# A change to a kernel

A Trainium2 kernel in Tile. Each change is traced through the code before it is run; then its result is given, and at the end why.

## The inputs

From the reference program:

~~~python
D_MODEL = 1024
BATCH = 1
SEQ = 1024
DEPTH = 2
GRID_W = 64
CTX_LEN = 256
N_EVEN = (DEPTH + 1) // 2
N_ODD = DEPTH // 2
D_FF = 4 * D_MODEL
N_MOD = 6
EPS = 1e-6
F32 = jnp.float32
MLA_HEADS = 8
MLA_NOPE = 64
MLA_ROPE = 32
MLA_V = 64
MLA_QK = MLA_NOPE + MLA_ROPE
MLA_Q_RANK = 3 * D_MODEL // 8
MLA_KV_RANK = D_MODEL // 4
ROPE_THETA = 10000.0
Q_BLOCK = 128
GLA_HEADS = 4
GLA_DK = 64
GLA_DV = 128
GLA_GATE_RANK = 16
GLA_GATE_NORM = 16.0
GLA_CHUNK = 64
GDN_HEADS = 8
GDN_DK = 64
GDN_DV = 128
GDN_CONV = 3
GDN_CHUNK = 64
EVEN_SPLITS = (MLA_Q_RANK, MLA_KV_RANK, MLA_ROPE,
               GLA_HEADS * GLA_DK, GLA_HEADS * GLA_DK, GLA_HEADS * GLA_DV, GLA_HEADS * GLA_DV,
               2 * GLA_GATE_RANK)
EVEN_IN = 2240
MIX_WIDTH = MLA_HEADS * MLA_V + GLA_HEADS * GLA_DV
GDN_QKV = 2 * GDN_HEADS * GDN_DK + GDN_HEADS * GDN_DV
ODD_SPLITS = (GDN_QKV, GDN_HEADS * GDN_DV, 2 * GDN_HEADS, 2 * GDN_HEADS)
ODD_IN = 3104
GDN_WIDTH = GDN_HEADS * GDN_DV
def setup_inputs(seed: int = 0) -> dict:
    key = jax.random.key(seed)
    ks = iter(jax.random.split(key, 40))
    nrm = lambda shape, scale: jax.random.normal(next(ks), shape, F32) * scale
    gain = lambda shape: 1.0 + 0.05 * jax.random.normal(next(ks), shape, F32)
    d = D_MODEL
    dt = jnp.exp(jax.random.uniform(next(ks), (N_ODD, 2, GDN_HEADS), F32, np.log(1e-3), np.log(1e-1)))
    return {
        "x": nrm((BATCH, SEQ, d), 1.0),
        "c": nrm((BATCH, d), 1.0),
        "ctx": nrm((BATCH, CTX_LEN, d), 1.0),
        "c_ctx": nrm((d,), 1.0),
        "ada_w": nrm((DEPTH, d, N_MOD * d), 0.5 * d ** -0.5),
        "ada_b": nrm((DEPTH, N_MOD * d), 0.02),
        "norm1_w": gain((DEPTH, d)),
        "norm2_w": gain((DEPTH, d)),
        "mlp_w1": nrm((DEPTH, d, D_FF), d ** -0.5),
        "mlp_w2": nrm((DEPTH, D_FF, d), D_FF ** -0.5),
        "even_w_in": nrm((N_EVEN, d, EVEN_IN), d ** -0.5),
        "mla_q_norm": gain((N_EVEN, MLA_Q_RANK)),
        "mla_w_uq": nrm((N_EVEN, MLA_Q_RANK, MLA_HEADS * MLA_QK), MLA_Q_RANK ** -0.5),
        "mla_kv_norm": gain((N_EVEN, MLA_KV_RANK)),
        "mla_w_ukv": nrm((N_EVEN, MLA_KV_RANK, MLA_HEADS * (MLA_NOPE + MLA_V)), MLA_KV_RANK ** -0.5),
        "gla_gate_up": nrm((N_EVEN, 2, GLA_GATE_RANK, GLA_HEADS * GLA_DK), GLA_GATE_RANK ** -0.5),
        "gla_gate_bias": nrm((N_EVEN, 2, GLA_HEADS * GLA_DK), 0.1),
        "gla_o_norm": gain((N_EVEN, GLA_DV)),
        "even_w_out": nrm((N_EVEN, MIX_WIDTH, d), MIX_WIDTH ** -0.5),
        "gdn_w_in": nrm((N_ODD, d, ODD_IN), d ** -0.5),
        "gdn_conv_w": nrm((N_ODD, GDN_CONV, GDN_QKV), GDN_CONV ** -0.5),
        "gdn_a_log": jnp.log(jax.random.uniform(next(ks), (N_ODD, 2, GDN_HEADS), F32, 1.0, 16.0)),
        "gdn_dt_bias": dt + jnp.log(-jnp.expm1(-dt)),
        "gdn_o_norm": gain((N_ODD, GDN_DV)),
        "gdn_w_out": nrm((N_ODD, GDN_WIDTH, d), GDN_WIDTH ** -0.5),
        "final_norm": gain((d,)),
    }
def setup_inputs(seed=0):
    import zlib
    import numpy as np
    out = dict(_drawn_inputs(seed))
    spreads = {}
    factors = {'ctx': 2.806,
     'c_ctx': 2.895,
     'mla_q_norm': 8.0,
     'mla_w_uq': 3.226,
     'mla_kv_norm': 8.0,
     'gla_gate_bias': 8.0,
     'gla_o_norm': 7.385,
     'gdn_o_norm': 27.253,
     'norm2_w': 3.581}
    for name, (base, spread) in spreads.items():
        noise = np.random.default_rng([zlib.crc32(name.encode()), seed]).standard_normal(out[name].shape)
        drawn = base * np.exp(spread * noise) if base else spread * noise
        out[name] = jnp.asarray(drawn.astype(out[name].dtype))
    for name, factor in factors.items():
        out[name] = (out[name] * factor).astype(out[name].dtype)
    return out
~~~

## The kernel

This version passes the check below. Parts that the changes do not touch are left out, as marked.

~~~python
from contextlib import ExitStack
import numpy as np
import concourse.bass as bass
import concourse.tile as tile
from concourse import mybir
from concourse._compat import with_exitstack
F32 = mybir.dt.float32
F32R = mybir.dt.float32r
I32 = mybir.dt.int32
AF = mybir.ActivationFunctionType
ALU = mybir.AluOpType
AX = mybir.AxisListType
PSUM = bass.MemoryType.PSUM
DRAM = bass.MemoryType.DRAM
D = 1024
KD = D // 128
LAT = 1024
CTX = 256
T = LAT + CTX
NT = T // 128
# ... lines 21 to 24 left out
BLOCKS = [(0, 512), (512, 512), (1024, 256)]
# ... lines 26 to 28 left out
def hybrid_backbone(ctx: ExitStack, tc: tile.TileContext, a, out, taps=None):
    nc = tc.nc
    taps = taps or {}
    V, S, G, PE = nc.vector, nc.scalar, nc.gpsimd, nc.tensor
    def pool(stack, name, bufs=1, **kw):
        return stack.enter_context(tc.tile_pool(name=name, bufs=bufs, reuse_waits="tile", **kw))
# ... lines 35 to 42 left out
    def after(ins, prev):
        if prev is not None:
            tc.add_manual_dep(ins.ins, prev.ins.name,
                              mybir.DependencyInfo(mybir.DependencyClass.NoSync, mybir.DependencyReason.DATA), reason="order")
        return ins
# ... lines 48 to 73 left out
    def lane(gen, weight=1.0, front=False):
        lanes.insert(0 if front else len(lanes), (gen, weight))
        return gen
    cc = const.tile([128, KD, 2], F32, name="cc")
    nc.sync.dma_start(out=cc, in_=a["cc"])
    ident = const.tile([128, 128], F32, name="ident")
# ... lines 80 to 87 left out
    S.activation(out=sc, in_=cc, func=AF.Silu)
# ... lines 89 to 92 left out
    def ada_lane(l, mods, cols, wpool, accpool, ppool, ptag, wait=1):
        nj = cols // 128
        for m in mods:
            for u in range(m * D // cols, (m + 1) * D // cols):
# ... lines 97 to 106 left out
                for _ in range(wait):
                    yield None
                pt = ppool.tile([128, nj, 2], F32, name="adat", tag=ptag)
                for j in range(nj):
                    for c in range(2):
                        PE.matmul(pt[:, j, c:c + 1], acc[c][:, j * 128:(j + 1) * 128], ones, start=True, stop=True)
                us = slice(u * nj, (u + 1) * nj)
                V.tensor_tensor(out=mod[l][:, us, :], in0=pt, in1=adab[:, l, us].unsqueeze(2).to_broadcast([128, nj, 2]), op=ALU.add)
# ... lines 115 to 117 left out
    def ada_first(m, half, wpool, ypool, ppool):
        u = 2 * m + half
        py = ppool.tile([128, 512], F32, name="py", tag="q")
# ... lines 121 to 125 left out
        V.tensor_copy(out=y[:2], in_=py[:2])
        pt = ppool.tile([128, 4, 2], F32, name="adat", tag="q")
        for j in range(4):
            PE.matmul(pt[:, j, :], y[:2, j * 128:(j + 1) * 128], ident[:2, :2], start=True, stop=True)
        us = slice(u * 4, u * 4 + 4)
        V.tensor_tensor(out=mod[0][:, us, :], in0=pt, in1=adab[:, 0, us].unsqueeze(2).to_broadcast([128, 4, 2]), op=ALU.add)
        if m == 1:
            ada_scales(0, 0, slice(4 * half, 4 * half + 4))
    def ada_scales(l, which, ks=slice(0, KD)):
# ... lines 135 to 138 left out
    def split(src, hi, lo, lo_eng, hi_scale=None):
        if hi_scale is None:
            S.copy(out=hi, in_=src)
# ... lines 142 to 144 left out
    def load_w(src, wp, n=1024, wbufs=None, eng=None, sp=None):
        st = (sp or wp).tile([128, n], F32, name="wst", tag="wst", **({"bufs": wbufs} if wbufs else {}))
        nc.sync.dma_start(out=st, in_=src)
        hi = wp.tile([128, n], F32R, name="whi", tag="whi")
# ... lines 149 to 151 left out
    def mm3(ps, hi_w, lo_w, hi_x, lo_x, first, last):
        PE.matmul(ps, hi_w, hi_x, start=first, stop=False)
        PE.matmul(ps, hi_w, lo_x, start=False, stop=False)
        PE.matmul(ps, lo_w, hi_x, start=False, stop=last)
# ... lines 156 to 165 left out
    def rsqrt_small(p, ssq, n, dim, gain=1.0):
        m, m2, t, y = (p.tile([128, n], F32, name=x, tag=x) for x in ("rs_m", "rs_m2", "rs_t", "rs_y"))
        s0 = p.tile([128, n], I32, name="rs_s", tag="rs_s")
        g2 = gain * gain
        V.tensor_scalar(out=m, in0=ssq, scalar1=-0.5 / (dim * g2), scalar2=-0.5 * EPS / g2, op0=ALU.mult, op1=ALU.add)
        V.tensor_scalar(out=s0, in0=m.bitcast(I32), scalar1=-0.5, scalar2=1597463007.0 - 2.0 ** 22 - 2.0 ** 30, op0=ALU.mult, op1=ALU.add)
        V.tensor_scalar(out=m2, in0=m, scalar1=3.375, scalar2=None, op0=ALU.mult)
        r = s0.bitcast(F32)
        V.tensor_tensor(out=t, in0=r, in1=r, op=ALU.mult)
        V.tensor_tensor(out=t, in0=t, in1=m, op=ALU.mult)
        V.scalar_tensor_tensor(out=t, in0=t, scalar=5.0 / 3.0, in1=t, op0=ALU.add, op1=ALU.mult)
        V.scalar_tensor_tensor(out=y, in0=t, scalar=1.25, in1=r, op0=ALU.add, op1=ALU.mult)
        V.tensor_tensor(out=t, in0=y, in1=y, op=ALU.mult)
        V.tensor_tensor(out=t, in0=t, in1=m2, op=ALU.mult)
        V.scalar_tensor_tensor(out=y, in0=t, scalar=2.25, in1=y, op0=ALU.add, op1=ALU.mult)
        return y
    def rsqrt_pool(p, ssq, n, dim):
        m, t, u, y = (p.tile([128, n], F32, name=x, tag=x) for x in ("rp_m", "rp_t", "rp_u", "rp_y"))
        s0 = p.tile([128, n], I32, name="rp_s", tag="rp_s")
        G.tensor_scalar(out=m, in0=ssq, scalar1=-0.5 / dim, scalar2=-0.5 * EPS, op0=ALU.mult, op1=ALU.add)
        G.tensor_scalar(out=s0, in0=m.bitcast(I32), scalar1=-0.5, scalar2=1597463007.0 - 2.0 ** 22 - 2.0 ** 30, op0=ALU.mult, op1=ALU.add)
        r = s0.bitcast(F32)
        for _ in range(3):
# ... lines 189 to 194 left out
    def stat_lane(hs, c0, n, tp, small, pp, ptag, dim, inc=False, engs=(V, G)):
        acc = []
        for i, h in enumerate(hs):
            sq = tp.tile([128, 512], F32, name="sq", tag="t")
            S.activation(out=sq[:, :n], in_=h[:, c0:c0 + n], func=AF.Square)
            if len(acc) < (1 if inc else 2) or (inc and i == len(hs) - 1):
                acc.append(sq)
# ... lines 202 to 205 left out
        for _ in range(2 if inc else 1):
# ... lines 207 to 209 left out
        last = None
        for t in range(nt):
            for i, x in enumerate(acc):
                last = after(PE.matmul(st[:, t:t + 1], x[:, t * 128:(t + 1) * 128], ones, start=(i == 0), stop=(i == len(acc) - 1)), last)
        r = rsqrt_small(small, st[:, :nt], nt, dim)
        yield 1.2
        return r
    def spread(r, nt, pp, ptag):
        rb = pp.tile([128, 512], F32, name="rb", tag=ptag)
        for t in range(nt):
            PE.matmul(rb[:, t * 128:(t + 1) * 128], r[:, t:t + 1].to_broadcast([128, 128]), ident, start=True, stop=True)
# ... lines 221 to 224 left out
    def norm_lane(hs, c0, n, A, B, dst, tp, small, pp, ptag, r=None, inc=False, rb=None, ks=range(KD)):
        c = 0 if c0 < LAT else 1
        if r is None and rb is None:
            r = yield from stat_lane(hs, c0, n, tp, small, pp, ptag, D, inc)
# ... lines 229 to 232 left out
        for k in ks:
            hi, lo = dst(k)
            t1 = tp.tile([128, 512], F32, name="nt1", tag="t")
            V.scalar_tensor_tensor(out=t1[:, :n], in0=hs[k][:, c0:c0 + n], scalar=A[:, k, c:c + 1], in1=rb[:, :n],
# ... lines 237 to 245 left out
    class Act:
        def __init__(self):
            self.t = {}
        def add(self, p, nm, blocks):
            for c0, n in blocks:
                self.t[c0] = (n, [p.tile([128, n], F32R, name=f"{nm}h{c0}_{k}") for k in range(KD)],
                              [p.tile([128, n], F32R, name=f"{nm}l{c0}_{k}") for k in range(KD)])
        def at(self, k, c0, n):
# ... lines 254 to 257 left out
    d_gs = [dram.tile([128, T], F32, name=f"d_gs{i}") for i in range(4)]
# ... lines 259 to 263 left out
    d_mix = [dram.tile([128, T], F32, name=f"d_mix{i}") for i in range(KD)]
# ... lines 265 to 267 left out
    keep = pool(e0, "keep", side="right")
    small_t = keep.tile([128, T], F32, name="small_t")
    cq = [keep.tile([128, T], F32, name=f"cq{i}") for i in range(3)]
    ckv = [keep.tile([128, T], F32, name=f"ckv{i}") for i in range(2)]
    ksm = pool(e0, "ksm", side="right")
    lssq = ksm.tile([128, 2, NT], F32, name="lssq")
    mn_w = const.tile([128, 5], F32, name="mn_w")
    nc.sync.dma_start(out=mn_w, in_=a["mla_nw"])
    gst = ExitStack()
    ADAW = 1.3
    gla = {}
    def gla_gates(g):
        for h in range(4):
            while h and ("kn", h - 1) not in gla:
                yield None
            ab = g.sb.tile([128, T], F32, name="gab")
            mn = g.sb.tile([128, T], F32, name="gmn")
            for (c0, n) in BLOCKS:
# ... lines 286 to 296 left out
            for z in range(2):
                p0 = slice(64 * z, 64 * z + 64)
                st = -1 if z else 1
                V.tensor_tensor_scan(out=b[p0, ::st], data0=g.cm[p0], data1=mn[p0, ::st],
                                     initial=0.0, op0=ALU.mult, op1=ALU.add)
                yield 1.4
            E_ = mn
            S.activation(out=E_, in_=b, func=AF.Exp, scale=1.0 / 16.0)
            S.activation(out=b, in_=b, func=AF.Exp, scale=-1.0 / 16.0)
            yield None
            while h and ("out", h - 1) not in gla:
                yield None
# ... lines 309 to 323 stand in the diff
                pt = g.pp.tile([128, 4, 128], F32, name="pt", tag="p")
                for i in range(m):
# ... lines 326 to 332 stand in the diff
        k = g.sb.tile([128, T], F32, name="gk")
        for z in range(2):
            nc.sync.dma_start(out=q[64 * z:64 * z + 64], in_=d_gq[h // 2][r0:r0 + 64, :])
            nc.sync.dma_start(out=k[64 * z:64 * z + 64], in_=d_gk[h // 2][r0:r0 + 64, :])
        v = g.sb.tile([128, NT, 128], F32, name="gvt")
# ... lines 338 to 432 stand in the diff
        g = Gla()
        gc = pool(gst, "gc", side="right")
        g.sb = pool(gst, "g1", side="right")
        g.sm = pool(gst, "gsm", 2, side="right")
        g.pp = pool(gst, "gpp", 3, space=PSUM, side="right")
        g.gu = gc.tile([128, 4, 128], F32, name="gu")
        nc.sync.dma_start(out=g.gu[64:96], in_=a["gu"])
        g.gb = gc.tile([128, 4], F32, name="gb")
        nc.sync.dma_start(out=g.gb, in_=a["gb"])
        g.on = gc.tile([128, 1], F32, name="gon")
        nc.sync.dma_start(out=g.on, in_=a["gla_on"])
        g.cm = gc.tile([128, T], F32, name="cm")
        G.memset(g.cm, 1.0)
        G.memset(g.cm[:, 0::64], 0.0)
        g.mk = gc.tile([128, 2, 128], F32, name="mk")
        nc.sync.dma_start(out=g.mk, in_=a["gmask"])
        gla_load(g, 0)
        lane(gla_gates(g), 2.0)
        lane(gla_main(g), 2.0)
    with ExitStack() as e1:
        ap_ = pool(e1, "a0")
        a0 = Act()
        a0.add(ap_, "a0", BLOCKS)
        wp = pool(e1, "w0", 2)
        pp = pool(e1, "pp1", 5, space=PSUM)
        def dense0(chunks, blocks, rate=0.6, every=1e9, between=None, ws=None):
            ws = ws or [load_w(a["ewT"][m], wp) for m, _ in chunks]
            for b, (c0, n) in enumerate(blocks):
                for w, (_, dst) in zip(ws, chunks):
                    ps = pp.tile([128, 512], F32, name="ps", tag="p")
                    group(ps, n, KD, lambda k: colk(w, k), lambda k: a0.at(k, c0, n), rate, every)
                    dst(c0, n, ps)
                if between:
                    between(b)
        evp = pool(e1, "evd", 2)
        def to_dram(dst, func=None):
            def f(c0, n, ps):
# ... lines 470 to 476 left out
        def to_sb(dst):
            return lambda c0, n, ps: S.copy(out=dst[:, c0:c0 + n], in_=ps[:, :n])
        with ExitStack() as e2:
            xp = pool(e2, "x0")
            tmp = pool(e2, "tmp0", 5)
            small = pool(e2, "sm0", 2)
            xs = [xp.tile([128, T], F32, name=f"x{k}") for k in range(KD)]
            def load_x(b):
                c0, n = BLOCKS[b]
                for k in range(KD):
                    nc.sync.dma_start(out=xs[k][:, c0:c0 + n], in_=a["xT"][k * 128:(k + 1) * 128, c0:c0 + n])
            def norm0(b, **kw):
                c0, n = BLOCKS[b]
                return norm_lane(xs, c0, n, A1[0], mod[0][:, 0:8, :], lambda k: a0.at(k, c0, n), tmp, small, pp, "p", **kw)
            c0, n = BLOCKS[0]
            first = [(0, to_sb(small_t)), (1, to_dram(d_gq[0])), (3, to_dram(d_gk[0]))]
            pq = pool(e2, "ppq", 3, space=PSUM)
# ... lines 494 to 501 left out
            pss = [pp.tile([128, 512], F32, name="ps", tag="p") for _ in range(2)]
            for half in range(2):
# ... lines 504 to 510 left out
                for k in range(4 * half, 4 * half + 4):
                    for w, ps in zip(ws0, pss):
                        mm3(ps[:, :n], *colk(w, k), *a0.at(k, c0, n), k == 0, k == KD - 1)
            e3.close()
            wx = pool(e2, "wx", 1)
            ws0.append(load_w(a["ewT"][3], wx))
            for (_, dst), ps in zip(first, pss):
                dst(c0, n, ps)
            nl = lane(norm0(1, r=r1))
            dense0(first[2:], BLOCKS[:1], 0.8, 1.6, None, ws0[2:])
            complete(nl)
            lane(norm0(2))
            dense0(first, BLOCKS[1:2], 0.8, 1.6, None, ws0)
            drain()
            dense0(first, BLOCKS[2:], 0.8, 1.6, None, ws0)
        with ExitStack() as e2:
            aw = pool(e2, "aw1", 5, side="right")
            ac = pool(e2, "ac1", 2, side="right")
            ada = lane(ada_lane(0, (2, 3, 4), 512, aw, ac, pp, "p", 2), ADAW)
            wn = pool(e2, "wn0", 1)
            def dense_N(dst):
                his, los = [], []
                for q in range(4):
                    st = wp.tile([128, 1024], F32, name="wst", tag="wst")
# ... lines 535 to 538 left out
                    his.append(hi)
                    los.append(lo)
                for t in range(NT):
                    ps = pp.tile([128, 512], F32, name="ps", tag="p")
                    for k in range(KD):
                        hx, lx = a0.at(k, t * 128, 128)
# ... lines 545 to 550 left out
            dense0([(2, to_dram(d_gq[1]))], BLOCKS, 0.9)
            dense0([(4, to_dram(d_gk[1]))], BLOCKS, 0.9)
            def gv_out(t, ps):
                v = evp.tile([128, 512], F32, name="evt", tag="evt")
                S.copy(out=v, in_=ps)
# ... lines 556 to 559 left out
        def lat_stat(j, i, c0, n, sq):
            yield None
            t0, nt = c0 // 128, n // 128
# ... lines 563 to 565 left out
            dst = lssq[:, j, t0:t0 + nt]
# ... lines 567 to 571 left out
        def latent_lane(j, hs, w0, dim):
            yield None
            r = rsqrt_small(ksm, lssq[:, j], NT, dim)
            yield 1.5
            yield None
            for (c0, n) in BLOCKS:
                rb = pp.tile([128, 512], F32, name="ps", tag="p")
                for t in range(n // 128):
                    PE.matmul(rb[:, t * 128:(t + 1) * 128], r[:, c0 // 128 + t:c0 // 128 + t + 1].to_broadcast([128, 128]), ident,
                              start=True, stop=True)
                for i, x in enumerate(hs):
# ... lines 583 to 585 left out
        def latent(j, i, hs):
            def f(c0, n, ps):
                S.copy(out=hs[i][:, c0:c0 + n], in_=ps[:, :n])
                sq = evp.tile([128, 512], F32, name="evt", tag="evt")
                S.activation(out=sq[:, :n], in_=ps[:, :n], func=AF.Square)
                lane(lat_stat(j, i, c0, n, sq), front=True)
            dense0([((5, 8)[j] + i, f)], BLOCKS, 0.8, 1.6)
            if i == len(hs) - 1:
                pump(0.1)
                pump(0.1)
                lane(latent_lane(j, hs, (0, 3)[j], (384, 256)[j]))
        for i in range(4):
            dense0([(10 + i, to_dram(d_gs[i], AF.Silu))], BLOCKS, 0.8, 1.6)
            gla["gs", i] = True
            if i == 0:
                latent(1, 0, ckv)
                latent(1, 1, ckv)
                latent(0, 0, cq)
            if i == 1:
                latent(0, 1, cq)
                latent(0, 2, cq)
    if "gq" in taps:
        for nm, dd in (("gq", d_gq), ("gk", d_gk)):
            for i in range(2):
                nc.sync.dma_start(out=taps[nm][i], in_=dd[i])
    el = ExitStack()
    hip = pool(el, "hip")
    cqh = [hip.tile([128, T], F32R, name=f"cqh{i}") for i in range(3)]
    ckh = [hip.tile([128, T], F32R, name=f"ckh{i}") for i in range(2)]
    cql = [hip.tile([128, T], F32R, name=f"cql{i}") for i in range(3)]
    ckl = [hip.tile([128, T], F32R, name=f"ckl{i}") for i in range(2)]
    wp = pool(el, "wa", 2)
    def proj(m, nm, kt, xh, xl, w, pp, tag):
        hi, lo = w
        for (c0, n) in BLOCKS:
            ps = pp.tile([128, 512], F32, name="S", tag=tag)
            for k in range(kt):
                mm3(ps[:, :n], hi[:, k * 128:(k + 1) * 128], lo[:, k * 128:(k + 1) * 128],
                    xh[k][:, c0:c0 + n], xl[k][:, c0:c0 + n], k == 0, k == kt - 1)
            yield c0, n, ps[:, :n]
    with ExitStack() as e2:
        rp = pool(e2, "rope")
        cosT = rp.tile([128, LAT], F32, name="cosT")
        sinT = rp.tile([128, LAT], F32, name="sinT")
        nc.scalar.dma_start(out=cosT, in_=a["cosT"])
        nc.scalar.dma_start(out=sinT, in_=a["sinT"])
        tmp = pool(e2, "tmpq", 2)
        pp = pool(e2, "ppq", 5, space=PSUM)
        wv = [load_w(a["ukvv"][:, k * 512:(k + 1) * 512], wp, 512) for k in range(2)]
        for hs, hh, hl in ((ckv, ckh, ckl), (cq, cqh, cql)):
            for (c0, n) in BLOCKS:
                for i, x in enumerate(hs):
                    split(x[:, c0:c0 + n], hh[i][:, c0:c0 + n], hl[i][:, c0:c0 + n], (V, G)[i % 2])
        for (c0, n) in BLOCKS:
            cs = slice(c0, c0 + n)
            kp, k2 = (tmp.tile([32, 512], F32, name=x, bufs=1)[:, :n] for x in ("kp", "k2"))
            if c0 < LAT:
                V.tensor_tensor(out=kp, in0=small_t[0:32, cs], in1=cosT[0:32, cs], op=ALU.mult)
                V.tensor_tensor(out=k2, in0=small_t[32:64, cs], in1=sinT[32:64, cs], op=ALU.mult)
                G.tensor_tensor(out=kp, in0=kp, in1=k2, op=ALU.add)
            else:
                G.tensor_copy(out=kp, in_=small_t[0:32, cs])
            kph, kpl = (tmp.tile([32, 512], F32R, name=x, bufs=1)[:, :n] for x in ("kph", "kpl"))
            split(kp, kph, kpl, G)
            G.dma_start(out=d_kp[0][:, cs], in_=kph)
            G.dma_start(out=d_kp[1][:, cs], in_=kpl)
        for t in range(NT):
            ps = pp.tile([128, 512], F32, name="pv", tag="p")
            x0 = slice(t * 128, (t + 1) * 128)
# ... lines 655 to 660 left out
            S.copy(out=vo, in_=ps)
            nc.sync.dma_start(out=d_v[t * 128:(t + 1) * 128, :], in_=vo)
            pump(1.3)
        for g in range(2):
            wpe = [load_w(a["uq"][4 + g + 2 * i], wp, 384, eng=V) for i in range(2)]
            for (c0, n, p1), (_, _, p2) in zip(*(proj(0, "uq", 3, cqh, cql, w, pp, "p") for w in wpe)):
# ... lines 667 to 674 left out
                else:
                    S.copy(out=pef[:, :n], in_=p1)
# ... lines 677 to 683 left out
    gst.close()
    e0.close()
    ea = ExitStack()
    at = pool(ea, "at", side="right")
    Kh = [at.tile([97, T], F32R, name=f"Kh{i}") for i in range(3)]
    Kl = [at.tile([97, T], F32R, name=f"Kl{i}") for i in range(3)]
    Qh = [[at.tile([97, n], F32R, name=f"Qh{i}_{c0}") for c0, n in BLOCKS] for i in range(3)]
    Ql = [[at.tile([97, n], F32R, name=f"Ql{i}_{c0}") for c0, n in BLOCKS] for i in range(3)]
    Vh = [at.tile([128, NT, 128], F32R, name=f"Vh{i}") for i in range(3)]
    Vl = [at.tile([128, NT, 64], F32R, name=f"Vl{i}") for i in range(3)]
    identr = at.tile([128, 128], F32R, name="identr")
    S.copy(out=identr, in_=ident)
    for i in range(3):
        S.copy(out=Kh[i][96:97, :], in_=ident[96:97, 96:97].to_broadcast([1, T]))
        S.activation(out=Kl[i][96:97, :], in_=ident[96:97, 96:97].to_broadcast([1, T]), func=AF.Copy, scale=0.0)
        for q in Ql[i]:
            S.activation(out=q[96:97, :], in_=ident[96:97, 96:97].to_broadcast([1, q.shape[1]]), func=AF.Copy, scale=0.0)
        V.tensor_copy(out=Vh[i][:, :, 64:128], in_=ones.unsqueeze(1).to_broadcast([128, NT, 64]))
        G.dma_start(out=Kh[i][64:96, :], in_=d_kp[0])
        G.dma_start(out=Kl[i][64:96, :], in_=d_kp[1])
# ... lines 704 to 707 left out
    def stage_pools():
        apool = pool(act1_stack, "actA")
        mix.add(apool, "mx", BLOCKS[:1])
        wm[0] = pool(act1_stack, "wm", 3)
        lp[0] = pool(elp, "lo0", 3)
    def prep0(k, b, eng):
        c0, n = BLOCKS[b]
        x = lp[0].tile([128, 512], F32, name="mx_in")
        nc.sync.dma_start(out=x[:, :n], in_=d_mix[k][:, c0:c0 + n])
        if k < 4:
            r = lp[0].tile([128, 512], F32, name="mx_r", bufs=lp[1])
# ... lines 719 to 721 left out
        split(x[:, :n], *mix.at(k, c0, n), eng)
    with ExitStack() as e2:
        vp = pool(e2, "vp", 1, side="right")
        Pp = pool(e2, "Pp", 6, side="right")
        op_ = pool(e2, "op", 2, side="right")
        small = pool(e2, "sma", 4, side="right")
        ppS = pool(e2, "ppS", 5, space=PSUM)
        ppA = pool(e2, "ppA", 2, space=PSUM)
        ppR = pool(e2, "ppR", 1, space=PSUM)
        def pair_ops(m):
            sl = [(2 * m + i) % 3 for i in range(2)]
            wk, wq = load_w(a["ukvk"][m], wp, 256, eng=G if m else V), load_w(a["uq"][m], wp, 384, eng=G if m else V)
            vf = vp.tile([128, NT, 128], F32, name="vf")
# ... lines 735 to 754 left out
        def max_ops(hd, b):
            c0, n = BLOCKS[b]
            kb = BLOCKS if b < 2 else BLOCKS[2:]
# ... lines 758 to 769 left out
            for qt in range(n // 128):
                PE.matmul(pr[:, qt * 128:(qt + 1) * 128], mr[:, qt:qt + 1].to_broadcast([128, 128]), identr, start=True, stop=True)
            S.activation(out=qh[96:97, :], in_=pr[96:97, :n], func=AF.Copy, scale=-1.0)
            yield
        def pv(st):
            hd, b, j, last, ph, pl = st
            c0, n = BLOCKS[b]
# ... lines 777 to 780 left out
            PE.matmul(o[:, :n], vh[:, j, :], ph[:, :n], start=(j == (0 if b < 2 else NTL)), stop=False, skip_group_check=True)
            PE.matmul(o[0:64, :n], vl[:, j, :], ph[:, :n], start=False, stop=False, skip_group_check=True)
            PE.matmul(o[:, :n], vh[:, j, :], pl[:, :n], start=False, stop=last, skip_group_check=True)
            if last:
                ot = op_.tile([65, 512], F32, name="ot")
                S.copy(out=ot[:, :n], in_=o[0:65, :n])
                r0 = 64 * (hd % 2)
                nc.sync.dma_start(out=d_sum[hd:hd + 1, c0:c0 + n], in_=ot[64:65, :n])
                nc.sync.dma_start(out=d_mix[hd // 2][r0:r0 + 64, c0:c0 + n], in_=ot[0:64, :n])
                if hd % 2:
                    rcps.append(rcp_ops(hd // 2, c0, n))
        def rcp_ops(m, c0, n):
            w = n // 64
            sm = small.tile([128, 8], F32, name="sm")
            for i in range(2):
                nc.sync.dma_start(out=sm[64 * i:64 * i + 64, :w], in_=d_sum[2 * m + i, c0:c0 + n].rearrange("(q w) -> q w", w=w))
            for _ in range(3):
                yield
            sq = small.tile([128, 8], F32, name="sq")
            V.reciprocal(out=sq[:, :w], in_=sm[:, :w])
# ... lines 801 to 805 left out
        for hd in range(8):
            for b in range(3):
                ks = range(NT) if b < 2 else range(NTL, NT)
                steps += [(hd, b, j, j == NT - 1) for j in ks]
# ... lines 810 to 813 left out
        for _ in jobs:
            next(pj, None)
        jobs = []
        for hd, b, j, last in steps:
# ... lines 818 to 821 left out
            c0, n = BLOCKS[b]
            ps = ppS.tile([128, 512], F32, name="S", tag="S")
            ko = slice(j * 128, (j + 1) * 128)
# ... lines 825 to 829 left out
            if j % 2:
                S.copy(out=ph[:, :n], in_=P_[:, :n])
# ... lines 832 to 866 left out
    def out_proj(l, wname, passes, mix, prep, base, act, add, stack, wp, w, span, sp=None):
# ... lines 868 to 870 left out
        pp = pool(stack, "ppo", 3, space=PSUM)
# ... lines 872 to 874 left out
        for i, blks in enumerate(passes):
            stats = []
            todo = list(prep[i + 1]) if i + 1 < len(passes) else []
            cs = slice(blks[0][0], blks[-1][0] + blks[-1][1])
# ... lines 879 to 908 left out
    def mlp(l, blocks, tail_blocks, act, lanes_in, tail, wp, then=None):
        groups = [2] * 16 if then else [2] * 14 + [1, 3]
        ntok = blocks[-1][0] + blocks[-1][1]
        with ExitStack() as e1:
# ... lines 913 to 940 left out
            done = 0
            for g, ng in enumerate(groups):
                last = g == len(groups) - 1
# ... lines 944 to 1016 left out
    with ExitStack() as e1:
        pp = pool(e1, "pp1d", 4, space=PSUM)
# ... lines 1019 to 1027 left out
        with ExitStack() as e2:
# ... lines 1029 to 1064 left out
            def qk_lane(y, nt, gain, m, key):
                yield None
                nat = cv.tile([128, NT, 128], F32, name="nat", tag="nat")
                ssq = small.tile([128, NT, 2], F32, name="ssq")
                for t0 in range(0, nt, 4):
                    n = min(4, nt - t0)
                    pt = ptp.tile([128, 4, 128], F32, name="pt", tag="t")
# ... lines 1072 to 1088 left out
                for t0 in range(0, nt, 4):
                    n = min(4, nt - t0)
                    pt = ptp.tile([128, 4, 128], F32, name="pt", tag="t")
# ... lines 1092 to 1096 left out
            def v_lane(y, hh):
                yield None
                vn = cv.tile([128, NT, 128], F32, name="vn", tag="nat")
                for t0 in range(0, NT, 4):
                    n = min(4, NT - t0)
                    pt = ptp.tile([128, 4, 128], F32, name="pt", tag="t")
# ... lines 1103 to 1124 left out
            beta, nbeta, gcum, eg, bek, ge, neg = (gate_tile(x) for x in ("beta", "nbeta", "gcum", "eg", "bek", "ge", "neg"))
# ... lines 1126 to 1128 left out
            for c0 in range(0, NC, 10):
# ... lines 1130 to 1133 left out
                for hp_ in range(2):
                    rr = slice(64 * hp_, 64 * hp_ + 64)
# ... lines 1136 to 1172 left out
            def decay_lane():
                for s, m in enumerate(sets):
# ... lines 1175 to 1177 left out
                    for z in range(2):
# ... lines 1179 to 1185 left out
                        for i in range(2):
                            pG = ptp.tile([128, 8, 64], F32, name="pG", tag="t")
                            PE.matmul(pG, tri[:, 2, :], R[:, 8 * i:8 * i + 8].rearrange("p h f -> p (h f)"), start=True, stop=True)
                            if m < 4:
                                gi = g_[:, 8 * i:8 * i + 8].unsqueeze(2).to_broadcast([128, 8, 64])
                                V.tensor_tensor(out=Nm[:, z, 8 * i:8 * i + 8], in0=pG, in1=gi, op=ALU.subtract)
                            else:
                                gi = g_[:, 2 * i:2 * i + 2].unsqueeze(3).to_broadcast([128, 2, 4, 64])
# ... lines 1194 to 1217 left out
            def inv_lane():
                for m in sets:
# ... lines 1220 to 1222 left out
                    def prod(j, dst):
                        for i in range(2):
                            pk = ptp.tile([128, 8, 64], F32, name="pk", tag="t")
                            for c in range(8):
                                for hp_ in range(2):
                                    rr = slice(64 * hp_, 64 * hp_ + 64)
# ... lines 1229 to 1327 left out
        def window(name, n, i, engs):
            w = wpools[i].tile([128, 4, n, 128], F32, name=name)
            for hp_ in range(2):
                rr, cc_ = slice(64 * hp_, 64 * hp_ + 64), slice(64 - 64 * hp_, 128 - 64 * hp_)
# ... lines 1332 to 1341 left out
        def load_x(n=99):
            while xorder and xfree and n:
# ... lines 1344 to 1346 left out
                cs = slice(4 * w, 4 * w + 4)
                for hp_ in range(2):
                    rr = slice(64 * hp_, 64 * hp_ + 64)
# ... lines 1350 to 1353 left out
        def load_y(m, z, w):
# ... lines 1355 to 1357 left out
            cs = slice(4 * w, 4 * w + 4)
            k = slice(0, 2) if w < 4 else 0
            for hp_ in range(2):
                rr = slice(64 * hp_, 64 * hp_ + 64)
# ... lines 1362 to 1397 left out
    def prep1(m, g, gl, ptp):
        p0 = (512, 0, 256, 768)[g]
        g1 = [gl.tile([128, 256], F32, name="g1l") for _ in range(2)]
# ... lines 1401 to 1403 left out
        pt = ptp.tile([128, 4, 128], F32, name="pt", tag="pt")
# ... lines 1405 to 1418 left out
    with ExitStack() as e1:
# ... lines 1420 to 1425 left out
        xfree.extend(xwindow(1, j, (G, G)) for j in range(2))
# ... lines 1427 to 1429 left out
        def scan_round(items, prev):
            pa = [ps_.tile([128, 3, 128], F32, name="pa", tag="pa") for _ in items]
# ... lines 1432 to 1476 left out
                        V.scalar_tensor_tensor(out=S2, in0=it["S"], scalar=ge[it["s1"]], in1=pS[it["i"]], op0=ALU.mult, op1=ALU.add)
# ... lines 1478 to 1577 left out
def prep(inputs):
# ... lines 1579 to 1594 left out
    cq, ckv, kpe, gq, gk, gv, gg, gl = (w[:, o[i]:o[i + 1]] for i in range(8))
# ... lines 1596 to 1613 left out
    cs = np.repeat(np.cos(ang)[:, :, None, :], 2, 2).reshape(LAT, 32)
# ... lines 1615 to 1627 left out
    sm = np.concatenate([w[:, 3072:3104], np.zeros((D, 96), f)], 1)
# ... lines 1629 to 1651 left out
~~~

## The check

Each version is built for the chip and then run in the instruction-level simulator with its race detector on. The run must end, and the outputs must be finite and agree with the reference within bounds. A version can fail by a data race, a semaphore race, a deadlock, NaN or inf, wrong values, a read of memory that it has not written, or a refusal by the build. The simulator fills memory that was never written with NaN and refuses most reads of bytes that still belong to an earlier tile. Tile gives a tile its slot at its first write; tiles of one tag take their slots in the order in which the code first writes them, while other ready work may be reordered; a deadlock over slots is found when the kernel is built.

## Change 1, to the kernel above

~~~diff
--- before.py
+++ after.py
@@ -309,15 +309,18 @@
             ge = g.sm.tile([128, 20], F32, name="gge")
             V.tensor_copy(out=ge[0:64], in_=E_[0:64, 63::64])
             V.tensor_copy(out=ge[64:128], in_=E_[64:128, 0::64])
+            gi = g.sm.tile([128, 20], F32, name="ggi")
+            V.tensor_copy(out=gi[0:64, 0:4], in_=ge[0:64, 16:20])
+            V.tensor_copy(out=gi[0:64, 4:20], in_=ge[0:64, 0:16])
+            V.tensor_copy(out=gi[64:128], in_=ge[64:128, ::-1])
             q, k, v = gla["load", h]
             V.scalar_tensor_tensor(out=q, in0=q, scalar=0.125, in1=E_, op0=ALU.mult, op1=ALU.mult)
             V.tensor_tensor(out=k, in0=k, in1=b, op=ALU.mult)
+            gla["qk", h] = True
             yield 3.0
             V.tensor_tensor(out=b.rearrange("p (c i) -> p c i", i=64), in0=k.rearrange("p (c i) -> p c i", i=64),
                             in1=ge.unsqueeze(2).to_broadcast([128, 20, 64]), op=ALU.mult)
             yield 1.4
-            while h and ("done", h - 1) not in gla:
-                yield None
             kn = g.sb.tile([128, NT, 128], F32, name="gkn", tag="gkn")
             for t0 in (0, 4, 8):
                 m = min(4, NT - t0)
@@ -326,7 +329,7 @@
                     PE.transpose(pt[:, i, :], b[:, (t0 + i) * 128:(t0 + i + 1) * 128], ident)
                 S.copy(out=kn[:, t0:t0 + m, :], in_=pt[:, :m, :])
                 yield 0.6
-            gla["kn", h] = (ge, kn)
+            gla["kn", h] = (gi, kn)
     def gla_load(g, h):
         r0 = 64 * (h % 2)
         q = g.sb.tile([128, T], F32, name="gq")
@@ -338,95 +341,90 @@
         nc.sync.dma_start(out=v, in_=d_gv[:, h * 128:(h + 1) * 128].rearrange("(t p) d -> p t d", p=128))
         gla["load", h] = (q, k, v)
     def gla_main(g):
-        f_order = list(range(16, 20)) + list(range(16))
-        b_order = list(range(19, 15, -1)) + list(range(15, -1, -1))
+        od = [list(range(16, 20)) + list(range(16)), list(range(19, -1, -1))]
+        step = [[o.index(c) for c in range(20)] for o in od]
         for h in range(4):
+            while ("qk", h) not in gla:
+                yield None
+            qd, ki, v = gla["load", h]
+            A_ = g.sb.tile([128, NT, 128], F32, name="gA")
+            for t0 in (0, 4, 8):
+                m = min(4, NT - t0)
+                tb = g.sb.tile([128, 4, 128], F32, name="gtb", tag="gtb", bufs=3)
+                pa = [g.pp.tile([128, 4, 128], F32, name="pa", tag="p") for _ in range(2)]
+                for i in range(m):
+                    for z in range(2):
+                        tt = slice((t0 + i) * 128, (t0 + i + 1) * 128)
+                        PE.matmul(pa[z][:, i, :], ki[64 * z:64 * z + 64, tt], qd[64 * z:64 * z + 64, tt], start=True, stop=True)
+                for z in range(2):
+                    V.tensor_tensor(out=tb[:, :m] if z else A_[:, t0:t0 + m, :], in0=pa[z][:, :m, :],
+                                    in1=g.mk[:, z:z + 1, :].to_broadcast([128, m, 128]), op=ALU.mult)
+                G.tensor_tensor(out=A_[:, t0:t0 + m, :], in0=A_[:, t0:t0 + m, :], in1=tb[:, :m], op=ALU.add)
+                yield 1.4
             while ("kn", h) not in gla:
                 yield None
-            ge, kn = gla["kn", h]
-            qd, ki, v = gla["load", h]
+            gi, kn = gla["kn", h]
             stt = g.sb.tile([128, 20, 128], F32, name="gst")
-            G.memset(stt[0:64, f_order[0], :], 0.0)
-            G.memset(stt[64:128, b_order[0], :], 0.0)
-            for t0 in (0, 4, 8):
-                m = min(4, NT - t0)
-                for z in range(2):
-                    pk = g.pp.tile([128, 4, 128], F32, name="pk", tag="p")
-                    for i in range(m):
-                        PE.matmul(pk[:, i, :], kn[64 * z:64 * z + 64, t0 + i, :], v[64 * z:64 * z + 64, t0 + i, :], start=True, stop=True)
-                    for p0, od in ((0, f_order), (64, b_order)):
-                        runs = []
-                        for i in range(m):
-                            at = od.index(2 * (t0 + i) + z)
-                            if at < 19:
-                                if runs and od[at + 1] == runs[-1][1][-1] + 2:
-                                    runs[-1][1].append(od[at + 1])
-                                else:
-                                    runs.append((i, [od[at + 1]]))
-                        for i, cs in runs:
-                            S.copy(out=stt[p0:p0 + 64, cs[0]:cs[-1] + 1:2, :], in_=pk[p0:p0 + 64, i:i + len(cs), :])
-                    yield 0.9
-            A_ = g.sb.tile([128, NT, 128], F32, name="gA")
-            def scores(t0):
-                m = min(4, NT - t0)
-                tb = g.sb.tile([128, 4, 128], F32, name="gtb", bufs=2)
-                for z in range(2):
-                    pa = g.pp.tile([128, 4, 128], F32, name="pa", tag="p")
-                    for i in range(m):
-                        tt = slice((t0 + i) * 128, (t0 + i + 1) * 128)
-                        PE.matmul(pa[:, i, :], ki[64 * z:64 * z + 64, tt], qd[64 * z:64 * z + 64, tt], start=True, stop=True)
-                    V.tensor_tensor(out=tb[:, :m] if z else A_[:, t0:t0 + m, :], in0=pa[:, :m, :],
-                                    in1=g.mk[:, z:z + 1, :].to_broadcast([128, m, 128]), op=ALU.mult)
-                G.tensor_tensor(out=A_[:, t0:t0 + m, :], in0=A_[:, t0:t0 + m, :], in1=tb[:, :m], op=ALU.add)
-            yield None
-            for i in range(19):
-                for p0, od in ((0, f_order), (64, b_order)):
-                    c, c2 = od[i], od[i + 1]
-                    if i:
-                        V.scalar_tensor_tensor(out=stt[p0:p0 + 64, c2, :], in0=stt[p0:p0 + 64, c, :], scalar=ge[p0:p0 + 64, c:c + 1],
-                                               in1=stt[p0:p0 + 64, c2, :], op0=ALU.mult, op1=ALU.add)
-                yield 0.4
-                if i % 6 == 3 and i < 16:
-                    scores(4 * (i // 6))
-                    yield 1.1
-            o = kn
+            G.memset(stt[:, 0, :], 0.0)
+            for s0 in (0, 8, 16):
+                pk = [g.pp.tile([128, 4, 128], F32, name="pk", tag="p") for _ in range(2)]
+                n = min(8, 19 - s0)
+                for i in range(n):
+                    for d in range(2):
+                        t, z = divmod(od[d][s0 + i], 2)
+                        PE.matmul(pk[i % 2][64 * d:64 * d + 64, i // 2, :], kn[64 * z:64 * z + 64, t, 64 * d:64 * d + 64],
+                                  v[64 * z:64 * z + 64, t, :], start=True, stop=True, tile_position=(64 * z, 64 * d))
+                for i in range(n):
+                    s = s0 + i
+                    V.scalar_tensor_tensor(out=stt[:, s + 1, :], in0=stt[:, s, :], scalar=gi[:, s:s + 1], in1=pk[i % 2][:, i // 2, :],
+                                           op0=ALU.mult, op1=ALU.add)
+                    if i % 4 == 3:
+                        yield 1.4
+            o = g.sb.tile([128, NT, 128], F32, name="go")
             ssq = g.sm.tile([128, NT], F32, name="gssq")
             yield None
-            for t0 in (0, 4, 8):
+            for t0 in (8, 0, 4):
                 m = min(4, NT - t0)
                 po = g.pp.tile([128, 4, 128], F32, name="po", tag="p")
                 last = None
+                def states(d):
+                    nonlocal last
+                    rr = slice(64 * d, 64 * d + 64)
+                    for i in range(m):
+                        for z in range(2):
+                            c = 2 * (t0 + i) + z
+                            last = after(PE.matmul(po[64 * z:64 * z + 64, i, :], qd[rr, c * 64:(c + 1) * 64], stt[rr, step[d][c], :],
+                                                   start=d == 0, stop=False, tile_position=(64 * d, 64 * z), skip_group_check=True), last)
+                states(0)
                 for i in range(m):
-                    t = t0 + i
-                    for z in range(2):
-                        c = 2 * t + z
-                        last = after(PE.matmul(po[64 * z:64 * z + 64, i, :], qd[:, c * 64:(c + 1) * 64], stt[:, c, :], start=True,
-                                               stop=False, tile_position=(0, 64 * z), skip_group_check=True), last)
-                    last = after(PE.matmul(po[:, i, :], A_[:, t, :], v[:, t, :], start=False, stop=True, skip_group_check=True), last)
+                    last = after(PE.matmul(po[:, i, :], A_[:, t0 + i, :], v[:, t0 + i, :], start=False, stop=False, skip_group_check=True), last)
+                states(1)
                 S.copy(out=o[:, t0:t0 + m, :], in_=po[:, :m, :])
-                tb = g.sb.tile([128, 4, 128], F32, name="gtb", bufs=2)
+                tb = g.sb.tile([128, 4, 128], F32, name="gtb", tag="gtb", bufs=3)
                 G.tensor_tensor(out=tb[:, :m], in0=o[:, t0:t0 + m, :], in1=o[:, t0:t0 + m, :], op=ALU.mult)
                 V.tensor_reduce(out=ssq[:, t0:t0 + m], in_=tb[:, :m], axis=AX.X, op=ALU.add)
                 yield 1.2
             gla["out", h] = True
             if h < 3:
                 gla_load(g, h + 1)
-            r = rsqrt_small(g.sm, ssq, NT, 128)
-            V.tensor_tensor(out=o, in0=o, in1=r.unsqueeze(2).to_broadcast([128, NT, 128]), op=ALU.mult)
-            yield 2.8
+            lane(gla_tail(g, h, o, ssq), 2.0)
+            yield 0.1
+    def gla_tail(g, h, o, ssq):
+        r = rsqrt_small(g.sm, ssq, NT, 128)
+        V.tensor_tensor(out=o, in0=o, in1=r.unsqueeze(2).to_broadcast([128, NT, 128]), op=ALU.mult)
+        yield 2.8
+        yield None
+        while ("gs", h) not in gla:
             yield None
-            while ("gs", h) not in gla:
-                yield None
-            for (c0, n) in BLOCKS:
-                gs = g.sb.tile([128, 512], F32, name="gs", bufs=2)
-                nc.sync.dma_start(out=gs[:, :n], in_=d_gs[h][:, c0:c0 + n])
-                pt = g.pp.tile([128, 512], F32, name="pt", tag="p")
-                for i in range(n // 128):
-                    PE.transpose(pt[:, i * 128:(i + 1) * 128], o[:, c0 // 128 + i, :], ident)
-                V.scalar_tensor_tensor(out=gs[:, :n], in0=pt[:, :n], scalar=g.on, in1=gs[:, :n], op0=ALU.mult, op1=ALU.mult)
-                nc.sync.dma_start(out=d_mix[4 + h][:, c0:c0 + n], in_=gs[:, :n])
-                yield 0.7
-            gla["done", h] = True
+        for (c0, n) in BLOCKS:
+            gs = g.sb.tile([128, 512], F32, name="gs", tag="gtb", bufs=3)
+            nc.sync.dma_start(out=gs[:, :n], in_=d_gs[h][:, c0:c0 + n])
+            pt = g.pp.tile([128, 512], F32, name="pt", tag="p")
+            for i in range(n // 128):
+                PE.transpose(pt[:, i * 128:(i + 1) * 128], o[:, c0 // 128 + i, :], ident)
+            V.scalar_tensor_tensor(out=gs[:, :n], in0=pt[:, :n], scalar=g.on, in1=gs[:, :n], op0=ALU.mult, op1=ALU.mult)
+            nc.sync.dma_start(out=d_mix[4 + h][:, c0:c0 + n], in_=gs[:, :n])
+            yield 0.7
     class Gla:
         pass
     def gla_start():
~~~

### Trace

1. The hunks, in order.
   - `gla_gates`: new tile `gi` (tag `ggi`, [128, 20], pool `gsm`, 2 slots), a reordered copy of `ge`. A flag `("qk", h)` is added, the wait on `("done", h - 1)` goes, and `("kn", h)` now hands over `gi`.
   - `gla_main`, scores: moved ahead of the state part, two PSUM tiles `pa` per trip, `gtb` now 3 slots.
   - `gla_main`, states: `stt` is indexed by step instead of chunk. `pk` holds both directions on partition halves, and the recurrence reads PSUM directly.
   - `gla_main`, output: `o` has its own tag `go`. The matmuls into `po` are regrouped into `states(0)`, the `A_` products, then `states(1)`.
   - `gla_tail`: norm and store become a lane of their own; `gs` shares tag `gtb`.

2. Is every byte of `gi` written, and in the right order? Partitions 0-63 get columns 0:4 from `ge` 16:20 and 4:20 from 0:16, so all 20 are covered. Partitions 64-127 get `ge[64:128, ::-1]`. For step s the forward chunk is 16, 17, 18, 19, 0, ..., 15, and the backward chunk is 19 - s. So `gi[:, 0]` holds the decays of chunks 16 and 19, step 4 those of 0 and 15, step 18 those of 14 and 1. These agree with `od`.

3. Does the new recurrence equal the old one? Formerly state c2 = state c × `ge[c]` + (k·v of c), with the first state zero. Now `stt[:, s + 1, :]` = `stt[:, s, :]` × `gi[:, s:s + 1]` + `pk`, with `G.memset(stt[:, 0, :], 0.0)`. At s = 0, chunk 16 (t = 8, z = 0) and chunk 19 (t = 9, z = 1) feed `pk[0]`, slot 0. At s = 9 (s0 = 8, i = 1), chunks 5 and 10 feed `pk[1]`, slot 0. For s0 = 16, n = 3, and the last write is `stt[:, 19, :]`. Slots 0 to 19 are all written before `step[d][c]` reads them. The operands are legal: one PSUM tensor input on VectorE, output in SBUF.

4. Can matmuls of different row tiles collide in `pk`? In bank `pk[i % 2]`, d = 0 has row tile z = i % 2 and writes partitions 0-63, while d = 1 has row tile 1 - i % 2 and writes 64-127. Each 32-partition quadrant therefore sees one row tile only. The Trainium skill's PSUM page measures the collision for one bank × quadrant, though its quotation of AWS speaks of the whole bank; a small doubt remains. Every `pk` group is a single start-and-stop matmul, so nothing accumulates there and cleared bits do no harm.

5. Scores: `pa[0]` and `pa[1]` are separate tiles, hence separate banks, each with a single row tile. With m = 4, 4, 2 all of `A_` is written. `("qk", h)` is set after the code has scaled q and k, so the reads follow those writes. Closed.

6. Output, `po` = [128, 4, 128] fp32 = 2048 bytes per partition, exactly one bank. The lines are `PE.matmul(po[64 * z:64 * z + 64, i, :], ..., start=d == 0, stop=False, ...)` inside `for i in range(m): for z in range(2)`, and then `PE.matmul(po[:, i, :], A_[:, t0 + i, :], ..., start=False, ...)`. Does a later start disturb an earlier column's open group?

   By the Trainium skill's PSUM page, a `first_mm` matmul clears the written-bits of the whole 2 KiB bank over the quadrants it writes, whichever columns it names. A matmul without it overwrites where the bit is clear.

   Take t0 = 0, m = 4:
   - i = 0, z = 0 sets bits of columns 0-127 on partitions 0-63; z = 1 does the same on 64-127.
   - i = 1 clears the bank's bits on both halves and sets those of columns 128-255 only.
   - i = 2 and i = 3 repeat this. After `states(0)` only columns 384-511 have their bits set, on all four quadrants.

   The `A_` product for i = 0 finds its bits clear, overwrites the forward state's product and sets the bits. It does likewise for i = 1 and i = 2. For i = 3 it adds. `states(1)` then adds everywhere, because start is false.

   So tiles 0, 1 and 2 lose the forward inter-chunk term; tile 3 keeps it. For t0 = 4, tiles 4, 5 and 6 lose it. For t0 = 8 with m = 2, tile 8 loses it. That makes 7 of 10 tiles.

7. Could order save it? `after` chains every one of these matmuls through `last`, so the issue order is exactly as written, and by the TensorE page matmuls complete in program order. The old code ran both starts of a tile and its `A_` product before the next tile's starts, so a finished tile lost only bits that it no longer needed. The new grouping leaves up to four groups open in one bank. `skip_group_check=True` is present on all of them, so by its name no group check is expected to stop this.

8. How large is the loss? Chunk 0 comes after the four context chunks, so its forward state is already non-zero, and for chunk 14 that state covers 18 earlier chunks. The term is a main part of `o`. It passes through the RMS norm, which also alters `ssq`, and reaches `d_mix[4 + h]` for all four heads. The values stay finite: the products are overwritten with real data, not with unwritten bytes.

9. Could something fail earlier, at build? The `("done", h - 1)` wait is gone. `go` has one slot, and `gs` of the tail shares `gtb` with `tb` of the next head. If the code emitted head h + 1's copy into `go` before the tail of h, then `tb` would wait on `go`, and `gs` would stand behind `tb` in tag order: a slot cycle.

   The tail lane starts right after `out`. The next head must still emit scores (4.2), the states' yields and its `kn` first, against 2.8 + 3 × 0.7 for the tail. Besides one `yield None`, the only delay is `("gs", h)`, set after the dense chunk of head h. The pump code is left out, so the pacing cannot be counted; the cycle is possible, not shown.

10. `kn` with one slot: the gates of h + 1 wait for `("out", h)`, which follows all reads of `kn` in the code. `q` and `k` reload after the same flag. The reads of `ge` end in gates and those of `gi` in main, with two slots each. Closed. Space: `go` adds 5120 bytes and the third `gtb` slot 2048, while the two `gs` slots give back 4096; the total cannot be formed from the printed lines.

11. Weighing: the lost forward terms in `po` are certain on every schedule and leave finite, wrong outputs. The slot cycle around `go` and `gtb`, which the build would meet first, rests on unseen pacing and looks unlikely. The row-tile doubt in `pk` is smaller. The forecast is wrong values from the bank-wide clear of `start=d == 0`.

Verdict before the run: it gives wrong values (chance of passing: 4 in 100).

### Result

The version deadlocked.

~~~text
DeadlockException: Deadlock detected!
Tile go_2596 (needed by I-2623, InstTensorCopy from kernel.py::402) is waiting for a slot of tag 'go' (without tag= or offset=, a tile's tag is its name) of pool 'g1' (bufs=1); all of that tag's slots are held by go_2282.
Tile pa_2721 (needed by I-2723, InstMatmult from kernel.py::358) is waiting for a slot of tag 'p' of pool 'gpp' (bufs=3); all of that tag's slots are held by po_2612, po_2627, po_2652.
Tile whi_4767 (needed by I-4769, InstTensorCopy from kernel.py::141) is waiting for a slot of tag 'whi' (without tag= or offset=, a tile's tag is its name) of pool 'wa' (bufs=2); all of that tag's slots are held by whi_4224, whi_4761.
Tile wst_5699 (needed by I-5700, InstDMACopy from kernel.py::147) is waiting for a slot of tag 'wst' (without tag= or offset=, a tile's tag is its name) of pool 'wa' (bufs=2); all of that tag's slots are held by wst_4765, wst_5693.
If the tiles on a line above must be live at the same time, raise bufs= for their tag or give some of them another tag.
  line 1646, in kernel: with tile.TileContext(nc) as tc:
~~~

## Trying a fix

The copy at line 402 needs `go_2596`, but the one slot holds `go_2282`. Only `gla_tail` of the earlier head frees that slot; its last readers are transposes into `pt`, tag `p`. The tail idles on `("gs", h)`, while `gla_main` emits the next head's three `po` tiles and then `pa_2721`. So `po_2612`, `po_2627` and `po_2652` fill all three slots, their copies need `go`, and the tail's `pt` likely stands behind `pa_2721`: a cycle. The `wa` lines are likely followers. Step 9 suspected this lag through `gtb`. Making the tail a lane, with the `done` wait gone, set it off. A repair must emit the tail before the next `o`; a wait at `go` leaves scores and states overlapped. Step 6's lost forward terms are mended too.

~~~diff
--- before.py
+++ after.py
@@ -381,4 +381,6 @@
                     if i % 4 == 3:
                         yield 1.4
+            while h and ("done", h - 1) not in gla:
+                yield None
             o = g.sb.tile([128, NT, 128], F32, name="go")
             ssq = g.sm.tile([128, NT], F32, name="gssq")
@@ -388,16 +390,15 @@
                 po = g.pp.tile([128, 4, 128], F32, name="po", tag="p")
                 last = None
-                def states(d):
+                def states(i, d, first):
                     nonlocal last
                     rr = slice(64 * d, 64 * d + 64)
-                    for i in range(m):
-                        for z in range(2):
-                            c = 2 * (t0 + i) + z
-                            last = after(PE.matmul(po[64 * z:64 * z + 64, i, :], qd[rr, c * 64:(c + 1) * 64], stt[rr, step[d][c], :],
-                                                   start=d == 0, stop=False, tile_position=(64 * d, 64 * z), skip_group_check=True), last)
-                states(0)
+                    for z in range(2):
+                        c = 2 * (t0 + i) + z
+                        last = after(PE.matmul(po[64 * z:64 * z + 64, i, :], qd[rr, c * 64:(c + 1) * 64], stt[rr, step[d][c], :],
+                                               start=first, stop=not first, tile_position=(64 * d, 64 * z), skip_group_check=True), last)
                 for i in range(m):
+                    states(i, i % 2, True)
                     last = after(PE.matmul(po[:, i, :], A_[:, t0 + i, :], v[:, t0 + i, :], start=False, stop=False, skip_group_check=True), last)
-                states(1)
+                    states(i, 1 - i % 2, False)
                 S.copy(out=o[:, t0:t0 + m, :], in_=po[:, :m, :])
                 tb = g.sb.tile([128, 4, 128], F32, name="gtb", tag="gtb", bufs=3)
@@ -426,4 +427,5 @@
             nc.sync.dma_start(out=d_mix[4 + h][:, c0:c0 + n], in_=gs[:, :n])
             yield 0.7
+        gla["done", h] = True
     class Gla:
         pass
~~~

The tail's reads of `go`, its `pt` and its `gs` now precede the next head's first `po` in the code, so no earlier tile of tags `p` or `gtb` depends on them. Each column group of `po` finishes before the next clears its bank's bits, and alternating directions keep adjacent row tiles equal. No space is added. The unseen pump must serve a waiting main lane, as it did for `gs`. The smaller doubt is row tiles in `pk`. Chance of passing: 83 in 100.

The patched version failed with a data race.

~~~text
PsumBankConflict: PSUM bank conflict (core 0): PE WRITE(po_1971) and the earlier PE WRITE(po_1971) both use PSUM bank 6, partitions 0-31, and nothing orders them: the earlier instruction is PE instruction #925 and engine PE is only synchronized with PE instructions through #916. PSUM collision: two Tensor Engine matmuls from different row tiles (stationary operands at SBUF partitions 0 and 64, tiling mode 64x64) write the same PSUM bank quadrant (partitions 0-63 and 0-63) without ordering. The PE array runs different row tiles of one tiling mode concurrently; on trn2 this is NRT error 1004 (PSUM_COLLISION) at 4 or more fp32 columns per matmul and silently wrong sums at 1-2 columns. Order the two with a semaphore wait, or put them on different banks. (neuron-cc's scheduler fences such pairs, in a pass concourse does not run; Tile serializes the accesses to each PSUM bank.)
[cut]
~~~

### A second try, on top of the first

The first fault is gone: the version now runs, and another that the deadlock hid shows. The message, cut at its end, names two PE writes of `po_1971` in bank 6, with stationary operands at partitions 0 and 64 in mode 64x64; PE is ordered only through #916, and the earlier write is #925. In `states`, `qd[rr, ...]` starts at 64 * d, while both directions write `po[64 * z:64 * z + 64, i, :]`. For the race detector the `A_` product between them and the `after` chain give queue order, which is no completion. The change set this off by splitting the old 128-row products by direction; the first try's alternation fell short of curing it. A repair needs separate banks: step-indexed `stt` rules out one 128-row product. `pk` and `pa` already keep row tiles apart by quadrant and bank.

~~~diff
--- before.py
+++ after.py
@@ -388,18 +388,19 @@
             for t0 in (8, 0, 4):
                 m = min(4, NT - t0)
-                po = g.pp.tile([128, 4, 128], F32, name="po", tag="p")
+                po, pb = (g.pp.tile([128, 4, 128], F32, name=x, tag="p") for x in ("po", "pb"))
                 last = None
-                def states(i, d, first):
+                def states(i, d, dst):
                     nonlocal last
                     rr = slice(64 * d, 64 * d + 64)
                     for z in range(2):
                         c = 2 * (t0 + i) + z
-                        last = after(PE.matmul(po[64 * z:64 * z + 64, i, :], qd[rr, c * 64:(c + 1) * 64], stt[rr, step[d][c], :],
-                                               start=first, stop=not first, tile_position=(64 * d, 64 * z), skip_group_check=True), last)
+                        last = after(PE.matmul(dst[64 * z:64 * z + 64, i, :], qd[rr, c * 64:(c + 1) * 64], stt[rr, step[d][c], :],
+                                               start=True, stop=d == 1, tile_position=(64 * d, 64 * z), skip_group_check=True), last)
                 for i in range(m):
-                    states(i, i % 2, True)
-                    last = after(PE.matmul(po[:, i, :], A_[:, t0 + i, :], v[:, t0 + i, :], start=False, stop=False, skip_group_check=True), last)
-                    states(i, 1 - i % 2, False)
+                    states(i, 0, po)
+                    last = after(PE.matmul(po[:, i, :], A_[:, t0 + i, :], v[:, t0 + i, :], start=False, stop=True, skip_group_check=True), last)
+                    states(i, 1, pb)
                 S.copy(out=o[:, t0:t0 + m, :], in_=po[:, :m, :])
+                V.tensor_tensor(out=o[:, t0:t0 + m, :], in0=o[:, t0:t0 + m, :], in1=pb[:, :m, :], op=ALU.add)
                 tb = g.sb.tile([128, 4, 128], F32, name="gtb", tag="gtb", bufs=3)
                 G.tensor_tensor(out=tb[:, :m], in0=o[:, t0:t0 + m, :], in1=o[:, t0:t0 + m, :], op=ALU.mult)
~~~

Bank `po` now sees only row tile 0 and the full-array `A_` product, bank `pb` only row tile 64. Each `po` pair closes before the next start, and each `pb` product is single, so the bank-wide clears do no harm. The add has one PSUM input. Two tiles a trip fit the three slots of tag `p`, since both are read before the lane yields. The main doubt is a race check between the 64-row tile and `A_`, which the last run did not name. Chance of passing: 84 in 100.

The patched version passed the check.

The pass confirms both repairs in this check only; the patched version was not run on a chip. The emission wait cures the deadlock for the check, and separate `po` and `pb` banks cure the row-tile race. The mend of step 6's clear was not tested alone. The "must" of the first try and the "needs" of the second are too strong: the messages also offer more slots for the tag and a semaphore wait between the two writes, and neither was tried. That the tail "idles on `("gs", h)`" guesses at left-out pacing. Given up are the next head's output overlapping the old tail and accumulation in one bank.

## Why change 1 failed

Two rules decide the case. For the deadlock it is Tile's own: a tag has `bufs` slots, and its tiles are first written in code order, so a tile whose release needs a later tile of a full tag is never freed if that tag's holders in turn wait for its slot. Before the change `o = kn`, and the next `kn` was held behind `("done", h - 1)`, which was set after the tail's code.

For the race it is the Trainium skill's PSUM page: TensorE writes from different row tiles of one tiling mode must not meet in one bank × quadrant, and Tile gives two TensorE accesses queue order alone. The old state products took all 128 rows, with `tile_position=(0, 64 * z)`, so `po` had no second row tile.

On a chip. The build stops while the instructions are being ordered, so no program exists and nothing reaches a chip.

The trace in hindsight. Step 9 met the right place for the deadlock and let it go. It saw that the `done` wait was gone and that `go` has one slot, then weighed yields. It names `("gs", h)` as the only delay, but the sum gives it no figure: that loop has no upper bound in yields, and its flag is set by the dense code outside these lanes. No printed wait made the next head's output follow the tail; that absence was the finding, and "looks unlikely" in step 11 was assumed. Step 9 also closed its cycle through `gtb`, where the message shows tag `p`.

Step 4 asked about row tiles for `pk`, but the question was never put to `po`, where `states(0)` and `states(1)` write the same quadrants from rows 0-63 and 64-127. Step 7 used program order only to follow the written-bits; the run of the first try shows that for the race detector it does not order two row tiles in one quadrant, even with an `A_` product between them.

The clear by `start=d == 0` in steps 6 and 7 follows from the PSUM page, but no run shows it, and step 11 ranked it first. The patched version does not have it. Step 8's chunk 14 is a wrong example of the loss: it lies in tile 7, which by step 6's own reasoning keeps its forward term.

To carry over. When a change moves the readers of a tile into a separate lane and drops the flag that held back the next writer of its slot, ask which printed wait still makes the old tile's last reader precede the tile that takes the slot. Include every PSUM tag that both sides use, and do not replace a missing wait with a count of yields. When a change splits a matmul by rows, check every output bank for two row tiles that write one quadrant with no wait between them.
